# A change to a kernel

A Trainium2 kernel in Tile. Each change is traced through the code before it is run; then its result is given, and at the end why.

## The inputs

From the reference program:

~~~python
D_MODEL = 1024
BATCH = 1
SEQ = 1024
DEPTH = 1
MEM_LEN = 256
M_HEADS = 4
M_DQK = 128
M_DV = 256
CHUNK = 128
CONV_K = 4
D_HEADS = 8
D_HD = 64
D_DV = 2 * D_HD
Q_BLOCK = 128
C_HEADS = 4
C_DQK = 128
C_DV = 256
D_FF = 4 * D_MODEL
N_BRANCH = 3
EPS = 1e-6
M_QK_W = M_HEADS * M_DQK
M_V_W = M_HEADS * M_DV
D_Q_W = D_HEADS * 2 * D_HD
D_V_W = D_HEADS * D_DV
C_Q_W = C_HEADS * C_DQK
C_V_W = C_HEADS * C_DV
IN_SPLIT_SIZES = (M_QK_W, M_QK_W, M_V_W, M_HEADS, M_HEADS, M_V_W, D_Q_W, D_Q_W, D_V_W, C_Q_W)
IN_COLS = sum(IN_SPLIT_SIZES)
kernel_name = 'hybrid_mlstm_diffattn_memxattn_block'
_drawn_inputs = setup_inputs
def setup_inputs(seed: int = 0) -> dict:
    key = jax.random.key(seed)
    ks = iter(jax.random.split(key, 40))
    def nrm(shape, scale):
        return scale * jax.random.normal(next(ks), shape, jnp.float32)
    def gain(shape):
        return 1.0 + nrm(shape, 0.02)
    L = DEPTH
    return {
        'x': nrm((BATCH, SEQ, D_MODEL), 1.0),
        'mem': nrm((BATCH, MEM_LEN, D_MODEL), 1.0),
        'norm_mix_g': gain((L, D_MODEL)),
        'w_in': nrm((L, D_MODEL, IN_COLS), D_MODEL ** -0.5),
        'b_igate': nrm((L, M_HEADS), 0.1),
        'b_fgate': jnp.linspace(3.0, 6.0, M_HEADS, dtype=jnp.float32)[None, :] + nrm((L, M_HEADS), 0.1),
        'conv_w': nrm((L, CONV_K, 2 * M_QK_W), CONV_K ** -0.5),
        'conv_b': nrm((L, 2 * M_QK_W), 0.02),
        'm_norm_g': gain((L, M_V_W)),
        'dq_norm_g': gain((L, D_HD)),
        'dk_norm_g': gain((L, D_HD)),
        'lam_q1': nrm((L, D_HD), 0.1),
        'lam_k1': nrm((L, D_HD), 0.1),
        'lam_q2': nrm((L, D_HD), 0.1),
        'lam_k2': nrm((L, D_HD), 0.1),
        'subln_g': gain((L, D_DV)),
        'cq_norm_g': gain((L, C_DQK)),
        'ck_norm_g': gain((L, C_DQK)),
        'mem_norm_g': gain((L, D_MODEL)),
        'w_mem_kv': nrm((L, D_MODEL, C_Q_W + C_V_W), D_MODEL ** -0.5),
        'w_gate': nrm((L, D_MODEL, N_BRANCH * D_MODEL), D_MODEL ** -0.5),
        'b_gate': nrm((L, N_BRANCH * D_MODEL), 0.02),
        'w_proj_m': nrm((L, M_V_W, D_MODEL), M_V_W ** -0.5),
        'w_proj_d': nrm((L, D_V_W, D_MODEL), D_V_W ** -0.5),
        'w_proj_c': nrm((L, C_V_W, D_MODEL), C_V_W ** -0.5),
        'w_out': nrm((L, D_MODEL, D_MODEL), D_MODEL ** -0.5),
        'norm_mlp_g': gain((L, D_MODEL)),
        'w_up': nrm((L, D_MODEL, D_FF), D_MODEL ** -0.5),
        'w_down': nrm((L, D_FF, D_MODEL), D_FF ** -0.5),
    }
def setup_inputs(seed=0):
    import zlib
    import numpy as np
    out = dict(_drawn_inputs(seed))
    spreads = {}
    factors = {'norm_mix_g': 2.979,
     'b_igate': 64.0,
     'conv_b': 61.391,
     'm_norm_g': 46.861,
     'dq_norm_g': 6.212,
     'dk_norm_g': 6.11,
     'lam_k2': 3.673,
     'subln_g': 34.201,
     'cq_norm_g': 8.0,
     'ck_norm_g': 8.0,
     'mem_norm_g': 8.0,
     'b_gate': 8.0,
     'norm_mlp_g': 8.98}
    for name, (base, spread) in spreads.items():
        noise = np.random.default_rng([zlib.crc32(name.encode()), seed]).standard_normal(out[name].shape)
        drawn = base * np.exp(spread * noise) if base else spread * noise
        out[name] = __import__('jax').numpy.asarray(drawn.astype(out[name].dtype))
    for name, factor in factors.items():
        out[name] = (out[name] * factor).astype(out[name].dtype)
    return out
~~~

## The kernel

This version passes the check below. Parts that the changes do not touch are left out, as marked.

~~~python
import math
from contextlib import ExitStack
import numpy as np
import concourse.bass as bass
import concourse.tile as tile
from concourse import mybir
from concourse.masks import make_identity
F32 = mybir.dt.float32
F32R = mybir.dt.float32r
AF = mybir.ActivationFunctionType
ALU = mybir.AluOpType
AX = mybir.AxisListType
PSUM = bass.MemoryType.PSUM
P = 128
# ... lines 15 to 25 left out
class Banks:
    def __init__(self, enter, name):
        self.pools = [enter(name=f"{name}{i}", bufs=1, space=PSUM) for i in range(8)]
    def tile(self, shape, dt, tag, name):
        return self.pools[int(tag[-1])].tile(shape, dt, tag=tag, name=name)
class Ring:
    def __init__(self, pools, again=0):
        self.pools, self.i, self.again = pools, -1, again
    def tile(self, *a, **k):
        if self.i == self.again - 1:
            self.i, self.again = -1, 0
        self.i += 1
        return self.pools[self.i % len(self.pools)].tile(*a, **k)
# ... lines 39 to 46 left out
class Layer:
    def __init__(self, tc, a, out):
        self.tc, self.nc, self.a, self.out = tc, tc.nc, a, out
        self.V, self.A = InOrder(tc, tc.nc.vector), tc.nc.scalar
        self.n = 0
    def name(self, s):
        self.n += 1
        return f"{s}_{self.n}"
# ... lines 55 to 87 left out
    def load_w(self, src, n, kper):
# ... lines 89 to 91 left out
        for k0 in range(0, nk, kper):
# ... lines 93 to 96 left out
            for i in range(kper):
                out.append((t[:, 0, i * n : (i + 1) * n], t[:, 1, i * n : (i + 1) * n]))
# ... lines 99 to 177 left out
    def mem_kv(self, pool, tmp, xs):
# ... lines 179 to 218 left out
        for g in range(2):
            w = self.load_w(a["wkv"][1 + g], 512, 2)
            yield
# ... lines 222 to 259 left out
    def branch_c(self, pool):
        nc, a = self.nc, self.a
        V = nc.vector
# ... lines 263 to 265 left out
        def stream():
            for t in range(NT):
                ps = self.mm_tile()
                for k in range(NK):
                    s = slice(t * P, (t + 1) * P)
                    self.mm3(ps, (self.hT[:, k, 0, s], self.hT[:, k, 1, s]), w[k], k == 0, k == NK - 1)
                    if k < NK - 1:
                        yield
# ... lines 274 to 281 left out
                yield
            for _ in range(64):
                next(self.gates)
                yield
        def turn(t):
# ... lines 287 to 291 left out
            Q[t].append(qT)
# ... lines 293 to 338 left out
        add = lambda p, f, *x: items.append((p, lambda: f(*x)))
# ... lines 340 to 352 left out
    def gate_load(self, pool=None):
# ... lines 354 to 363 left out
        self.gw.append((t[:, 0], t[:, 1]))
        self.gate_n = n + 1
    def gate_steps(self, runs):
# ... lines 367 to 369 left out
        for run in runs:
            for r in range(run):
# ... lines 372 to 374 left out
                for q in range(4):
# ... lines 376 to 380 left out
                    for k in range(NK):
# ... lines 382 to 385 left out
                        if k < NK - 1:
                            yield
# ... lines 388 to 390 left out
                    yield
# ... lines 392 to 401 left out
    def m_gates(self, pool, gi, gf):
        nc = self.nc
        V = nc.vector
# ... lines 405 to 423 left out
        V.scalar_tensor_tensor(out=s, in0=s, scalar=2.0, in1=u, op0=ALU.mult, op1=ALU.mult)
        V.scalar_tensor_tensor(out=s, in0=f_, scalar=0.0, in1=s, op0=ALU.min, op1=ALU.subtract)
        V.memset(z, 0.0)
        V.tensor_tensor_scan(b, s, z, 0.0, op0=ALU.add, op1=ALU.add)
        V.tensor_sub(aa, i_, b)
        V.tensor_tensor_scan(ca, aa, aa, NEG, op0=ALU.max, op1=ALU.max)
# ... lines 430 to 432 left out
        yield
# ... lines 434 to 442 left out
        yield
# ... lines 444 to 466 left out
        yield
# ... lines 468 to 474 left out
    def branch_m(self, pool, gp, tail, gnext):
        nc, a = self.nc, self.a
        V, G = nc.vector, nc.gpsimd
# ... lines 478 to 490 left out
        def pieces():
            while src:
                d, hd, s, n = src.pop(0)
                d[hd] = []
                for k in range(0, NK, 2):
                    raw = self.rp.tile([P, 528], F32, tag="raw", name=self.name("raw"))
                    nc.sync.dma_start(raw[:, 0 : 2 * n].rearrange("p (k n) -> p k n", k=2), s[:, k : k + 2, :])
                    for i in range(2):
                        t = self.wp.tile([P, 2, 264], F32R, tag="w", name=self.name("w"))
                        self.split(t[:, 0, 0:n], t[:, 1, 0:n], raw[:, i * n : (i + 1) * n])
                        d[hd].append((t[:, 0, 0:n], t[:, 1, 0:n]))
                        yield
# ... lines 503 to 506 left out
        def v_tile(hd, t):
            w, n = wv[hd], 264 if hd == 3 else 256
            ps = self.mm_tile(n)
            for k in range(NK):
                s = slice(t * P, (t + 1) * P)
                self.mm3(ps, (self.hT[:, k, 0, s], self.hT[:, k, 1, s]), w[k], k == 0, k == NK - 1)
                if k < NK - 1:
                    yield
# ... lines 515 to 519 left out
            yield
        def f_tile(w, m, hf, use):
            ps = self.mm_tile()
            s, c = slice(hf * 512, (hf + 1) * 512), slice(m * P, (m + 1) * P)
            for k in range(NK):
                self.mm3(ps, (w[k][0][:, c], w[k][1][:, c]), (self.hT[:, k, 0, s], self.hT[:, k, 1, s]), k == 0, k == NK - 1)
                if k < NK - 1:
                    yield
            use(ps)
            yield
        def conv(hd, hf, j, ps):
# ... lines 531 to 537 left out
            h["pre"].append(x)
# ... lines 539 to 549 left out
            h["cv"].append(c)
# ... lines 551 to 662 left out
        def ogate(hd, hf, ps):
            t_ = pool.tile([P, 512], F32, tag="tho", name=self.name("tho"))
            nc.scalar.activation(t_, ps, AF.Tanh, scale=0.5)
            H[hd, hf]["tho"].append(t_)
        filler = self.gates
        def stream():
            for t in range(NT):
                yield from v_tile(3, t)
            for n in range(8):
                hd, hf = heads[n // 2], n % 2
                H[hd, hf] = {"pre": [], "cv": [], "tho": []}
                for j in range(2):
                    yield from f_tile(wqk[hd], j, hf, lambda ps: conv(hd, hf, j, ps))
                if hd != 3:
                    for i in range(4):
                        yield from v_tile(hd, hf * 4 + i)
                for m in range(2):
                    yield from f_tile(wo[hd], m, hf, lambda ps: ogate(hd, hf, ps))
                if n == 0:
                    for _ in range(32):
                        next(filler)
                        yield
            for i in range(tail * 32):
# ... lines 686 to 688 left out
                yield
# ... lines 690 to 694 left out
        add = lambda p, f, *x: items.append((p, lambda: f(*x)))
# ... lines 696 to 705 left out
        add(96, src.append, (wqk, -1, None, 0)) if False else None
# ... lines 707 to 718 left out
        for n in range(8):
            hd, hf = heads[n // 2], n % 2
            e = Epos[n]
            late = n == 0
# ... lines 723 to 739 left out
    def d_gemm(self, pool, kv, done):
        nc = self.nc
        V = nc.vector
        late = []
        def prep(raws, rr, vh):
# ... lines 745 to 762 left out
            def k_():
# ... lines 764 to 768 left out
                kv.append((qT, kk[:, 0], kk[:, 1], vh, rr))
# ... lines 770 to 788 left out
        yield
        for j in range(16):
# ... lines 791 to 795 left out
            for i in range(4):
                t = hf * 4 + i
                ps = self.mm_tile(384)
                for k in range(NK):
# ... lines 800 to 810 left out
                    while late and late[0][0] <= i * NK + k:
                        late.pop(0)[1]()
                    if k < NK - 1:
                        yield True
# ... lines 815 to 820 left out
                vh.append(v)
                V.tensor_reduce(rr[:, i], scr.rearrange("p (a d) -> p a d", a=4), axis=AX.X, op=ALU.add)
                raws.append(rw)
                yield True
            rl = rr.rearrange("p a b -> p (a b)")
            self.rsqrt_mean(rl, rl, 64, 16)
            late = prep(raws, rr, vh)
            assert j < 4 or done[0] >= (j // 2 - 1) * 8
        for n in range(NK * 4):
            next(self.gates)
            while late and late[0][0] <= n:
                late.pop(0)[1]()
            yield True
    def branch_d(self, pool, sums, gemm, kv, done):
        nc = self.nc
        V = nc.vector
# ... lines 837 to 875 left out
        def combine(s):
            n = (s % 8 + 1) * P
            pe, t8 = info[s]
            V.reciprocal(t8[:, 6:8], t8[:, 4:6])
            V.scalar_tensor_tensor(
                out=t8[:, 7:8], in0=t8[:, 7:8], scalar=t8[:, 4:5], in1=self.nlam, op0=ALU.mult, op1=ALU.mult
            )
            V.scalar_tensor_tensor(
                out=pe[0][:, 0:n], in0=pe[1][:, 0:n], scalar=t8[:, 7:8], in1=pe[0][:, 0:n], op0=ALU.mult, op1=ALU.add
            )
        def turn(s, h2):
# ... lines 887 to 896 left out
            info[s].append(aT)
# ... lines 898 to 921 left out
        def norm(hh, part):
            o = oS[hh]
            if part == 0:
# ... lines 925 to 930 left out
            if part == 1:
                V.tensor_mul(o, o, info["so"].unsqueeze(2).broadcast_to([P, 4, P]))
            if part == 2:
# ... lines 934 to 939 left out
        for n in range(60):
            fill(1)
            if n % 4 == 3:
                next(sums, None)
        for s in range(NS + 4):
# ... lines 945 to 967 left out
            if s < NS:
                fill(1)
                combine(s)
# ... lines 971 to 976 left out
    def h_sums(self, pool):
        nc, V, G = self.nc, self.nc.vector, self.nc.gpsimd
        for kp in range(4):
            b, ts = [], []
            for k in range(2):
                t = pool.tile([P, D], F32, tag=("dpe0", "daT")[kp % 2], name=self.name("hb"))
                V.tensor_add(t, f32(self.hT[:, 2 * kp + k, 0]), f32(self.hT[:, 2 * kp + k, 1]))
                b += [t[:, 0:512], t[:, 512:]]
                ts.append(t)
                yield
            V.tensor_sub(b[1], b[0], b[1])
            G.tensor_sub(b[0], b[2], b[0])
            yield
            V.tensor_sub(b[2], b[2], b[1])
            V.tensor_sub(b[3], b[3], b[2])
            for k in range(2):
                nc.sync.dma_start(self.hcd[kp, k], ts[k])
            yield
    def wino_gates(self, base):
        nc, V, A, G = self.nc, self.nc.vector, self.nc.scalar, self.nc.gpsimd
        one = lambda name, bufs=1: base.enter_context(tc.tile_pool(name=name, bufs=bufs, reuse_waits="tile"))
        tc = self.tc
        gtp, ev, x3, x6 = one("fgt", 2), one("fev", 2), one("fx3"), one("fx6")
        x5, x4, r0, r1, r2 = one("fx5"), one("fx4"), one("fr0"), one("fr1"), one("fr2")
        rr = Ring([r2, r1, r0])
# ... lines 1002 to 1016 left out
        def wsp():
            n = len(W)
            if n < 56:
# ... lines 1020 to 1023 left out
                W.append(t)
                if j == 6:
                    load(2 * u + 3 + kk)
        def x_(q, kp, i):
            if q >= 3:
                return X[q][:, kp, i]
            k, hf = divmod(q + 1, 2)
            return self.hT[:, 2 * kp + k, i, hf * 512 : hf * 512 + 512]
# ... lines 1032 to 1043 left out
        for u in range(4):
# ... lines 1045 to 1049 left out
            for j, (l, q) in enumerate(self.PROD):
                ps = self.mm_tile()
                for kp in range(4):
                    w = W[u * 14 + 2 * j + kp // 2]
                    c = slice(kp % 2 * P, kp % 2 * P + P)
                    self.mm3(ps, (w[:, 0, c], w[:, 1, c]), (x_(q, kp, 0), x_(q, kp, 1)), kp == 0, kp == 3)
                    if kp % 2:
# ... lines 1057 to 1076 left out
                    out(0, u2)
        self.pinned = False
    PROD = ((0, 0), (1, 2), (4, 4), (5, 5), (2, 6), (3, 3), (6, 1))
    def wino_t(self, b, V):
        G = self.nc.gpsimd
        t = self.xtp.tile([P, 4, 512], F32, tag="xt", name=self.name("xts"))
        V.tensor_sub(t[:, 0], b[:, 0], b[:, 1])
        G.tensor_sub(t[:, 2], b[:, 2], b[:, 0])
        V.tensor_sub(t[:, 1], b[:, 2], t[:, 0])
        V.tensor_sub(t[:, 3], b[:, 3], t[:, 1])
        return t
    def wino_x(self, kp, load):
        b = load(kp)
        t = self.wino_t(b, self.nc.vector)
        xo = self.xop[kp].tile([P, 7, 2, 512], F32R, tag="xo", name=self.name("xo"))
        self.split(xo[:, 0:3, 0], xo[:, 0:3, 1], b[:, 1:4])
        self.split(xo[:, 3:7, 0], xo[:, 3:7, 1], t)
        return xo
    def wino_s(self, r):
        G = self.nc.gpsimd
        G.tensor_add(r[:, 4], r[:, 0], r[:, 3])
        G.tensor_sub(r[:, 5], r[:, 4], r[:, 1])
        G.tensor_sub(r[:, 6], r[:, 1], r[:, 0])
        G.tensor_sub(r[:, 7], r[:, 2], r[:, 5])
    def wino_steps(self, srcs, wrp, wop, lead):
        raws, W = [], []
        def raw():
            n = len(raws)
            if n < len(srcs):
                r = wrp.tile([P, 8, P], F32, tag="wraw", name=self.name("wraw"))
                self.nc.sync.dma_start(r[:, 0:4], srcs[n])
                self.wino_s(r)
                raws.append(r)
        def wsp(n, split=self.split2, more=True):
            m = len(W)
            if m < len(srcs) and m <= n + lead:
                wo = wop.tile([P, 7, 2, P], F32R, tag="wo", name=self.name("wo"))
                split(wo[:, :, 0], wo[:, :, 1], raws[m][:, 1:8])
                W.append(wo)
            if more:
                raw()
        return raw, wsp, W
    def wino(self, ws, load, use, first, parts):
        V, A = self.V, self.A
        self.pinned = True
        runs = [(0, (0, 1)), (1, (0, 1, 2, 3)), (0, (2, 3))] + [(u, (0, 1, 2, 3)) for u in range(2, len(ws))]
        raw, wsp, W = self.wino_steps([ws[u][:, kp] for u, kps in runs for kp in kps], self.wrp, self.wop, 3)
        X = {}
        raw()
        wsp(0, self.split)
        X[0] = self.wino_x(0, load)
        wsp(0, self.split)
        X[1] = self.wino_x(1, load)
        X[2] = self.wino_x(2, load)
        raw()
        wsp(0, self.split)
        tl = lambda n: self.ev.tile([P, 512], F32, tag=n, name=self.name(n))
        def combine(ms, psum):
            m1, m2, m6, m7, m4, m5, m3 = ms
            u2, c11, u3, c21 = m1, m2, m7, m4
            if psum:
                u2, c11, u3, c21 = (tl(n) for n in ("u2", "c11", "u3", "c21"))
                A.copy(u2, m1)
            V.tensor_add(c11, u2, m2)
            V.tensor_add(u2, u2, m6)
            V.tensor_add(u3, u2, m7)
            V.tensor_add(c21, u3, m4)
            V.tensor_add(u3, u3, m5)
            V.tensor_add(u2, u2, m5)
            V.tensor_add(u2, u2, m3)
            return u2, c11, u3, c21
        todo = {}
        n = -1
        for r, (u, kps) in enumerate(runs):
            bank = lambda j: f"p{(7 * r + j + 4) % 8}"
            ps = [self.pw.tile([P, 512], F32, tag=bank(j), name=self.name(f"p{j}")) for j in range(7)]
            for kp in kps:
                n += 1
                if n == 2:
                    X[3] = self.wino_x(3, load)
# ... lines 1157 to 1163 stand in the diff
                    for f in todo.pop(n, []):
                        next(f)
            if r == 0:
                part = parts()
                for t, m in zip(part, ps):
                    A.copy(t, m)
                wsp(n)
            elif r == 2:
                for t, m in zip(part, ps):
# ... lines 1173 to 1184 stand in the diff
                g = use(u, cs)
                if r == 1:
                    late = g
                else:
                    for f in todo.pop(n, []):
                        next(f)
                    next(g)
                    todo.setdefault(n + 1, []).append(g)
        for g in sum(todo.values(), []):
            next(g)
        self.nwino = len(runs)
        self.pinned = False
    def k_tiles(self, pool, rawp, src):
        out = []
        for k in range(NK):
            raw = rawp.tile([P, D], F32, tag="kraw", name=self.name("kraw"))
            self.nc.sync.dma_start(raw, src[k])
            t = pool.tile([P, 2, D], F32R, tag="kt", name=self.name("kt"))
            self.split(t[:, 0], t[:, 1], raw)
            out.append(t)
        return out
    def group(self, w, x, use, outer):
        q4 = [(m, hf) for m in range(2) for hf in range(2)]
        def step(ps, m, hf, k):
            c = slice(m * P, (m + 1) * P)
            self.mm3(ps, (w[k][0][:, c], w[k][1][:, c]), (x(k, 0, hf), x(k, 1, hf)), k == 0, k == NK - 1)
        if outer:
            ps = [self.mm_tile() for _ in q4]
            for k in range(NK):
                for p, (m, hf) in zip(ps, q4):
                    step(p, m, hf, k)
            for p, (m, hf) in zip(ps, q4):
                use(m, hf, p)
        else:
            for m, hf in q4:
                p = self.mm_tile()
                for k in range(NK):
                    step(p, m, hf, k)
                use(m, hf, p)
    def tail(self):
        tc, nc, a = self.tc, self.nc, self.a
        V, G = nc.vector, nc.gpsimd
# ... lines 1227 to 1233 stand in the diff
        with ExitStack() as c0:
            E = lambda *x, **k: c0.enter_context(tc.tile_pool(*x, **k))
            one = E(name="tone", bufs=1)
            ones = one.tile([P, P], F32, name="ones")
            G.memset(ones, 1.0)
            rb = one.tile([P, D], F32, name="rb2")
            sp = E(name="ssq", bufs=1)
            ssq = sp.tile([P, D], F32, tag="ssq", name="ssq")
            self.gl = E(name="gl", bufs=2)
            with ExitStack() as c1:
                E = lambda *x, **k: c1.enter_context(tc.tile_pool(*x, **k))
                self.pmm, self.kmm, self.nmm = Banks(E, "pmm2"), 8, 3
                if True:
                    mtp = E(name="mtp", bufs=1)
                    mlp = E(name="mlp", bufs=16)
                    op = E(name="op", bufs=2)
                    hole = E(name="hole", bufs=1).tile([P, 7 * 256], F32, name="hole")
                    V.memset(hole[:, 0:1], 0.0)
                    ysp = Ring([E(name=f"ys{i}", bufs=1) for i in range(9)][::-1])
# ... lines 1253 to 1258 stand in the diff
                        ys = self.k_tiles(ysp, rawp, self.yd[b])
                        for g in range(4):
                            def merge(m, hf, ps):
                                ft = g * 2 + m
                                t = fetch(self.gdr, b * 8 + ft, hf)
                                if bi == 0:
                                    mg[ft, hf] = mlp.tile([P, 512], F32, tag="ml", name=self.name("mg"))
                                o = mg[ft, hf] if bi == 0 else t
                                V.scalar_tensor_tensor(out=o, in0=t, scalar=1.0, in1=ps, op0=ALU.add, op1=ALU.mult)
                                if bi == 1:
                                    G.tensor_add(mg[ft, hf], mg[ft, hf], t)
                                if bi == 2:
                                    V.tensor_add(t, mg[ft, hf], t)
                                    lo[ft, hf] = mlp.tile([P, 512], F32R, tag="ml", name=self.name("ml"))
                                    self.split(hi[ft][hf], lo[ft, hf], t)
                            w = self.load_w(a[("wpm", "wpd", "wpc")[b]][g], 256, 4)
                            self.group(w, lambda k, i, hf: cut(ys[k], i, hf), merge, g == 0)
                    for g in range(4):
                        def res(m, hf, ps):
                            f = g * 2 + m
                            s = slice(hf * 512, (hf + 1) * 512)
                            x = fetch(a["xT"], f, hf)
                            V.scalar_tensor_tensor(out=x, in0=ps, scalar=0.5, in1=x, op0=ALU.mult, op1=ALU.add)
                            nc.sync.dma_start(half(self.x1d, f, hf), x)
                            if f == 0:
                                nc.scalar.activation(ssq[:, s], x, AF.Square)
                            else:
                                q = op.tile([P, 512], F32, tag="sq", name=self.name("sq"))
                                nc.scalar.activation(q, x, AF.Square)
                                G.tensor_add(ssq[:, s], ssq[:, s], q)
                            h = op.tile([P, 512], F32, tag="h2", name=self.name("h2"))
                            nc.scalar.activation(h, x, AF.Copy, scale=self.vec[:, R_MLP + f : R_MLP + f + 1])
                            nc.sync.dma_start(half(self.h2d, f, hf), h)
                        w = self.load_w(a["wout"][g], 256, 4)
                        self.group(w, lambda k, i, hf: lo[k, hf] if i else hi[k][hf], res, g == 0)
            self.pw = Banks(lambda *x, **k: c9.enter_context(tc.tile_pool(*x, **k)), "pw")
            with ExitStack() as c1:
                E = lambda *x, **k: c1.enter_context(tc.tile_pool(*x, **k))
                one_ = lambda n: E(name=n, bufs=1)
                xo2, xo3, wr2, wr3, self.ev, wop1, self.xtp, self.xrp, xo0, xo1, wr0, wr1 = (
                    one_(n)
                    for n in ("xo2", "xo3", "wr2", "wr3", "ev", "wop1", "xtp", "xrp", "xo0", "xo1", "wr0", "wr1")
                )
                wop2 = [one_(f"wop2{i}") for i in range(3)]
                self.xop = (xo0, xo1, xo2, xo3)
                self.wrp, self.wop = Ring([wr0, wr1, wr2, wr3], 2), Ring([wop1, *wop2])
                dp, ap = one_("dgp"), one_("prt")
                def load(kp):
                    b = self.xrp.tile([P, 4, 512], F32, tag="xr", name=self.name("xr"))
                    nc.sync.dma_start(
                        b.rearrange("p (k h) n -> p k (h n)", k=2),
                        self.h2d[2 * kp : 2 * kp + 2].rearrange("k p n -> p k n"),
                    )
                    return b
                def use_up(u, cs):
                    b = self.xrp.tile([P, 4, 512], F32, tag="xr", name=self.name("rq"))
                    for i in (1, 3, 2, 0):
                        hf = i % 2
                        self.V.tensor_mul(cs[i], cs[i], rb[:, hf * 512 : (hf + 1) * 512])
                        self.A.activation(cs[i], cs[i], AF.Relu)
                        self.A.activation(b[:, i], cs[i], AF.Square)
                    self.A.dma_start(self.rd[u, :, 0:3], b[:, 1:4])
                    yield
                    t = self.wino_t(b, self.V)
                    nc.sync.dma_start(self.rd[u, :, 3:7], t)
                    yield
                def rstd():
                    bank = yield
                    ps = self.pw.tile([P, 512], F32, tag=bank, name=self.name("px"))
                    for t in range(NT):
                        self.mm(ps[:, t : t + 1], ssq[:, t * P : (t + 1) * P], ones[:, 0:1], start=True, stop=True)
                    st = dp.tile([P, NT], F32, tag="st", name="st2")
                    V.tensor_copy(st, ps[:, 0:NT])
                    self.rsqrt_mean(st, st, D, NT)
                    bank = yield
                    dg = dp.tile([P, NT, P], F32, tag="dg", name="dg")
                    for t in range(NT):
                        V.tensor_scalar_mul(dg[:, t], self.ident, st[:, t : t + 1])
                    for hf in range(2):
                        bank = yield
                        ps = self.pw.tile([P, 512], F32, tag=bank, name=self.name("px"))
                        for i in range(4):
                            self.mm(ps[:, i * P : (i + 1) * P], ones, dg[:, hf * 4 + i], start=True, stop=True)
                        nc.scalar.copy(rb[:, hf * 512 : (hf + 1) * 512], ps)
                    yield
                rs = rstd()
                next(rs)
                def parts():
                    t = [ap.tile([P, 512], F32, name=f"pt{i}") for i in range(3)]
                    t += [self.gl.tile([P, 512], F32, tag="gl", name=f"pt{i}") for i in (3, 4)]
                    q = sp.tile([P, D], F32, tag="ssq", name="pt5")
                    return t + [q[:, 0:512], q[:, 512:]]
                self.wino([a["wup"][u] for u in range(16)], load, use_up, rs.send, parts)
        self.down()
        c9.close()
    def down(self):
        tc, nc, a = self.tc, self.nc, self.a
        V = nc.vector
        half = lambda d, f, hf: d[f, :, hf * 512 : (hf + 1) * 512]
        with ExitStack() as c1:
            one_ = lambda n: c1.enter_context(tc.tile_pool(name=n, bufs=1))
            def accum(pool, n, pad):
                accs.extend(pool.tile([P, 512], F32, name=f"acc{len(accs) + i}") for i in range(n))
                if pad:
                    pool.tile([P, pad], F32, name=self.name("pad"))
            accs = []
            a0 = one_("acc0")
            accum(a0, 2, 128)
            x01 = one_("dx01")
# ... lines 1368 to 1381 stand in the diff
            xp = (((x00, 0, 3), (x01, 3, 2), (x02, 5, 2)), *(((x, 0, 3), (x, 3, 4)) for x in (x1, x2, x3)))
            acc = [accs[7 * g : 7 * g + 7] for g in range(4)]
            kp = lambda q: q if q < 16 else q - 16
            self.pinned = True
            V, A_ = self.V, self.A
            passes = [(p % 4, tuple(range(p, 4 + p))) for p in range(16)]
            last = len(passes) - 1
            steps = [(g, q) for g, qs in passes for q in qs]
            raw, wsp, W = self.wino_steps([a["wdown"][g][:, kp(q)] for g, q in steps], wr, wo, 2)
            X, use1, use9 = {}, {}, {}
            for n, (g, q) in enumerate(steps):
                use1.setdefault(q, n)
                use9[q] = n
            def xdma(q):
                X[q] = []
                for pool, i, n in xp[q % 4]:
                    t = pool.tile([P, n, 2, 512], F32R, tag=f"x{i}", name=self.name("xd"))
                    nc.sync.dma_start(f32(t[:, :, 1]), self.rd[kp(q), :, i : i + n])
                    X[q].append(t)
            def xsplit(q, parts=(0, 1, 2), split=self.split2):
                for i, t in enumerate(X[q]):
                    if i in parts:
                        split(t[:, :, 0], t[:, :, 1], f32(t[:, :, 1]))
            def operand(q, j):
                for t in X[q]:
                    if j < t.shape[1]:
                        return t[:, j, 0], t[:, j, 1]
                    j -= t.shape[1]
            def side(n):
                wsp(n)
                for q in use1:
                    if q >= 4 and use9[q - 4] == n:
                        xdma(q)
                for q in use1:
                    if q >= 3 and n == use1[q] - 3:
                        xsplit(q, (0,))
                    if q >= 3 and n == use1[q] - 2:
                        xsplit(q, (1, 2))
            xdma(0)
            raw()
            raw()
            xsplit(0, split=self.split)
            wsp(0, self.split, False)
            xdma(1)
            wsp(0, self.split)
            xsplit(1, split=self.split)
            xdma(2)
            wsp(0, self.split)
            xsplit(2, split=self.split)
            xdma(3)
            n = -1
            seen = set()
            for p, (g, qs) in enumerate(passes):
                A = acc[g]
                new = g not in seen
                seen.add(g)
                ps = [
                    self.pw.tile([P, 512], F32, tag=f"p{(7 * (self.nwino + p) + j + 4) % 8}", name=self.name(f"p{j}"))
                    for j in range(7)
                ]
                for run in (qs[0:1], qs[1:2], qs[2:4]) if p == last else [(q,) for q in qs]:
                    for j, (l, x) in enumerate(self.PROD):
                        for i, q in enumerate(run):
                            w = W[n + 1 + i]
                            self.mm3(ps[j], (w[:, l, 0], w[:, l, 1]), operand(q, x), q == qs[0], q == qs[-1])
                    n += len(run)
                    if q != qs[-1]:
                        side(n)
                if new:
                    for j, f, hf in ((1, 0, 1), (6, 0, 0), (4, 1, 1), (5, 1, 0)):
                        nc.sync.dma_start(A[j], half(self.x1d, 2 * g + f, hf))
                    V.tensor_sub(A[6], A[6], A[5])
                if p <= last - 4:
                    for j in range(7):
                        if new and j in (0, 2, 3):
                            A_.copy(A[j], ps[j])
                        else:
                            V.tensor_add(A[j], A[j], ps[j])
                    side(n)
                    if p == last - 4:
# ... lines 1462 to 1489 left out
                else:
                    m1, m2, m6, m7, m4, m5, m3 = ps
                    A_.copy(a1, m1)
                    add(a2, a2, m2)
                    add(a2, a2, a1)
                    o(0, 1, a2)
                    add(a1, a1, m6)
                    add(a6, a6, a1)
                    add(a1, a1, m7)
                    add(a4, a4, a1)
                    add(a4, a4, m4)
                    o(1, 1, a4)
                    add(a7, a7, a1)
                    add(a7, a7, m5)
                    o(1, 0, a7)
                    add(a6, a6, m5)
                    add(a6, a6, m3)
                    o(0, 0, a6)
            self.pinned = False
    def run(self):
        tc, nc = self.tc, self.nc
        with ExitStack() as ctx:
            E = lambda *x, **k: ctx.enter_context(tc.tile_pool(*x, **k))
            self.cp = E(name="consts", bufs=1)
            with tc.tile_pool(name="ctmp", bufs=1) as ctmp, tc.tile_pool(name="ptc", bufs=1, space=PSUM) as self.ptp:
# ... lines 1515 to 1534 left out
            with ExitStack() as c1:
                E1 = lambda *x, **k: c1.enter_context(tc.tile_pool(*x, **k))
                self.pmm = E1(name="pmm", bufs=1, space=PSUM)
                self.ptp = E1(name="ptp", bufs=2, space=PSUM)
                self.psc = E1(name="psc", bufs=2, space=PSUM)
                hp = E1(name="hp", bufs=1)
                self.hT = hp.tile([P, NK, 2, S], F32R, name="hT")
                with ExitStack() as c2:
                    E2 = lambda *x, **k: c2.enter_context(tc.tile_pool(*x, **k))
                    kv = E2(name="kv", bufs=1)
                    self.wp = E2(name="wp", bufs=4)
                    self.rp = E2(name="rp", bufs=3)
                    with tc.tile_pool(name="ptmp", bufs=1) as tmp0, tc.tile_pool(name="ptmp2", bufs=2) as tmp, tc.tile_pool(name="ptmp8", bufs=8) as tmp8:
                        class T:
                            def tile(_, shape, dt, tag, name):
                                p = tmp8 if tag == "xk" else tmp if tag in ("mx", "sq", "r1", "r4") else tmp0
                                return p.tile(shape, dt, tag=tag, name=name)
                        self.phase_x(kv, T())
                    self.gates = self.gate_steps((2, 1, 1, 1, 3))
                    with tc.tile_pool(name="pc", bufs=2) as pc, tc.tile_pool(name="pc1", bufs=1) as pc1, tc.tile_pool(name="pc3", bufs=5) as pc3, tc.tile_pool(name="pc4", bufs=6) as pc4, tc.tile_pool(name="wpc", bufs=8) as self.gwp, tc.tile_pool(name="rpc", bufs=2) as self.grp:
                        class T2:
                            def tile(_, shape, dt, tag, name):
                                p = {"cpe": pc4, "cpT": pc3, "cscr": pc1, "gt": pc1, "cqT": pc1}.get(tag, pc)
                                return p.tile(shape, dt, tag=tag, name=name)
# ... lines 1559 to 1561 left out
                gnext = cg.enter_context(tc.tile_pool(name="wgn", bufs=8, side="right"))
                with ExitStack() as c2:
                    E2 = lambda name, bufs: c2.enter_context(tc.tile_pool(name=name, bufs=bufs, reuse_waits="tile"))
# ... lines 1565 to 1567 left out
                        def tile(_, shape, dt, tag, name):
                            p = pm3 if tag == "pre" else pm if tag in ("tho", "cv", "Ch", "C", "hss", "den") else pm1
                            return p.tile(shape, dt, tag=tag, name=name)
                    self.gpool, self.gwp, self.grp = T3(), self.wp, self.rp
                    self.branch_m(T3(), gm, 1, gnext)
                with tc.tile_pool(name="wpg", bufs=13, reuse_waits="tile") as self.wp, tc.tile_pool(name="rpg", bufs=3, reuse_waits="tile") as self.rp:
                    self.gwp, self.grp = self.wp, self.rp
                    with ExitStack() as c3:
                        E3 = lambda name, bufs: c3.enter_context(tc.tile_pool(name=name, bufs=bufs, reuse_waits="tile"))
# ... lines 1577 to 1586 left out
                            def tile(_, shape, dt, tag, name):
                                tag = "dscr2" if tag == "gt" else tag
                                p = {
                                    "draw": pd5, "drr": pdv, "dv": pdv2, "dk": self.pd4, "dpe1": pdm, "daT": pd3, "dst": pd3,
                                    "dscr": pds, "dsg": pds, "dscr2": pdy, "y": pdy, "doS": pdo, "dso": pdo,
                                }.get(tag, pd)
                                return p.tile(shape, dt, tag=tag, name=name)
# ... lines 1594 to 1597 left out
                        sums = self.h_sums(self.gpool)
                        for n in range(32):
                            next(self.gates)
                            if n % 2 == 0:
                                next(sums)
                        cg.close()
                        self.pd4 = E3("pd4", 4)
                        self.branch_d(T4(), sums, gemm, kv, done)
# ... lines 1606 to 1649 left out
def kernel(**inputs):
    import concourse.bacc as bacc
    from concourse.bass_utils import run_bass_kernel_spmd
# ... lines 1653 to 1664 left out
~~~

## The check

Each version is built for the chip and then run in the instruction-level simulator with its race detector on. The run must end, and the outputs must be finite and agree with the reference within bounds. A version can fail by a data race, a semaphore race, a deadlock, NaN or inf, wrong values, a read of memory that it has not written, or a refusal by the build. The simulator fills memory that was never written with NaN and refuses most reads of bytes that still belong to an earlier tile. Tile gives a tile its slot at its first write; tiles of one tag take their slots in the order in which the code first writes them, while other ready work may be reordered; a deadlock over slots is found when the kernel is built.

## Change 1, to the kernel above

~~~diff
--- before.py
+++ after.py
@@ -1157,7 +1157,7 @@
                 w, x = W[n], X[kp]
                 for j, (l, q) in enumerate(self.PROD):
                     self.mm3(ps[j], (w[:, l, 0], w[:, l, 1]), (x[:, q, 0], x[:, q, 1]), kp == kps[0], kp == kps[-1])
-                    if (r, kp, j) in ((0, 1, 1), (1, 1, 6), (1, 2, 6), (1, 3, 3)):
+                    if (r, kp, j) in ((0, 1, 2), (1, 1, 3), (1, 2, 3), (1, 3, 3)):
                         first(bank(7))
                 if kp != kps[-1]:
                     wsp(n)
@@ -1173,12 +1173,15 @@
                     V.tensor_add(t, t, m)
                 wsp(n)
                 def whole():
-                    c = combine(part, False)
-                    yield
-                    yield from use(0, c)
+                    m1, m2, m6, m7, m4, m5, m3 = part
+                    for sums in (((m2, m1), (m1, m6), (m7, m1)), ((m4, m7), (m7, m5)), ((m1, m5), (m1, m3))):
+                        for o, i in sums:
+                            V.tensor_add(o, o, i)
+                        yield
+                    yield from use(0, (m1, m2, m7, m4))
                 next(late)
                 g = whole()
-                todo.update({n + 1: [late], n + 3: [g], n + 5: [g], n + 8: [g]})
+                todo.update({n + 1: [late], **{n + i: [g] for i in (6, 10, 14, 18, 22)}})
             else:
                 cs = combine(ps, True)
                 wsp(n)
@@ -1227,7 +1230,7 @@
         half = lambda d, f, hf: d[f, :, hf * 512 : (hf + 1) * 512]
         cut = lambda t, i, hf: t[:, i, hf * 512 : (hf + 1) * 512]
         def fetch(d, f, hf):
-            t = self.gl.tile([P, 512], F32, tag="gl", name=self.name("gl"))
+            t = gls.tile([P, 512], F32, tag="gl", name=self.name("gl"))
             nc.sync.dma_start(t, half(d, f, hf))
             return t
         c9 = ExitStack()
@@ -1253,6 +1256,7 @@
                     rawp = E(name="yrp", bufs=2)
                     self.rp = E(name="rp2", bufs=2)
                     self.wp = E(name="wp2", bufs=4)
+                    gls = Ring([self.gl, E(name="gl2", bufs=2)])
                     hi = [[mtp.tile([P, 512], F32R, name=f"mh{k}_{hf}") for hf in range(2)] for k in range(NK)]
                     mg, lo = {}, {}
                     for bi, b in enumerate((2, 0, 1)):
@@ -1368,14 +1372,14 @@
             x3 = one_("dx3")
             a1 = one_("acc1")
             accum(a1, 14, 0)
-            x02 = one_("dx02")
+            wr = [one_("dwr0"), one_("dwr1")]
             a2 = one_("acc2")
             accum(a2, 4, 0)
-            wr = [one_("dwr2")]
+            wr.append(one_("dwr2"))
             a3 = one_("acc3")
             accum(a3, 8, 768)
             x1, x2 = one_("dx1"), one_("dx2")
-            wr = Ring([one_("dwr0"), one_("dwr1")] + wr)
+            x02, wr = one_("dx02"), Ring(wr)
             wo = Ring([one_(f"dwo{i}") for i in range(3)])
             x00 = one_("dx00")
             accs = accs[2:] + accs[:2]
~~~

### Trace

1. The diff, hunk by hunk.
   - H1: the trigger points of `first(bank(7))` move from j = 1, 6, 6, 3 to j = 2, 3, 3, 3. It touches PSUM tags p3 and p2.
   - H2: `whole()` splits the sums of `part` into groups and its later calls move in `todo`. It touches the `part` tiles, `xr` in `xrp` (bufs=1) and `xt` in `xtp` (bufs=1).
   - H3: `fetch` takes its tile from `gls`.
   - H4: `gls = Ring([self.gl, E(name="gl2", bufs=2)])`, which adds 2 × 2 KiB inside c1.
   - H5: in `down`, pools dwr0, dwr1 and dx02 change places, and the `wr` ring order becomes dwr0, dwr1, dwr2.

2. H1, count and banks. `bank(j)` is p(7r+j+4)%8. For r=0 the seven tiles use p4, p5, p6, p7, p0, p1, p2, and bank(7) is p3. For r=1 they use p3, p4, p5, p6, p7, p0, p1, and bank(7) is p2.
   The calls are (0,1,2), (1,1,3), (1,2,3), (1,3,3), four in number. `rstd` is primed once and has four `bank = yield` points: the statistic, the diagonal, then two halves. Four sends match, and the last stops at the closing `yield`.

3. H1, order. Does the statistic's px in p3 come before run 1's first write of p3? The send occurs in run 0, kp 1, before any run-1 matmul, so px is the earlier tile in the tag.
   Is p2 free for the halves? Run 0's j=6 tile in p2 is emptied by `A.copy(t, m)` after run 0, in code before run 1's sends. `rb` is filled at (1,3,3), before the first `use_up`, which follows run 1. `ssq` is read by the first send, before `parts()` allocates pt5 over it. This hunk orders properly.

4. H2, arithmetic. The old `combine(part, False)` has u2=m1, c11=m2, u3=m7, c21=m4. Its sums are m2+=m1, m1+=m6, m7+=m1, m4+=m7, m7+=m5, m1+=m5, m1+=m3. The new tuples give the same pairs in the same sequence, and the result (m1, m2, m7, m4) is the same tuple. Values are unchanged.

5. H2, number of calls. The groups are three: (m2,m1),(m1,m6),(m7,m1); then (m4,m7),(m7,m5); then (m1,m5),(m1,m3). Each ends in a `yield`, and `use_up` has two more, so five calls are legal. The keys are n+6, 10, 14, 18, 22, also five, so there is no StopIteration.

6. H2, concrete numbers. `n` starts at -1. Run 0 covers n=0,1; run 1 covers 2..5; run 2 covers 6,7. At the update n=7, so late is called at 8 and g0 at 13, 17, 21, 25, 29. Run 3 is 8..11, run 4 is 12..15, run 5 is 16..19, run 6 is 20..23, run 7 is 24..27 and run 8 is 28..31. There are 64 steps in all, so every key is met. Ordinary generators get their first call at a run's end (11, 15, 19, 23, 27) and their second at 12, 16, 20, 24, 28. No key is overwritten.

7. H2, the life of `xr`. `use_up` makes `b = self.xrp.tile(... tag="xr" ...)` in its first part and reads it in its second through `self.wino_t(b, self.V)`. With g0:
   - calls at 13, 17, 21 only add into `part`;
   - the call at 25 creates b0 and writes it by `self.A.activation(b[:, i], cs[i], AF.Square)`;
   - the call at 29 runs `wino_t(b0)`.
   Between them, at n=27, run 7 ends: `next(g)` creates b7 under the same tag. At n=28 comes `wino_t(b7)`, and only at 29 `wino_t(b0)`.
   `xrp` is `one_("xrp")`, one slot. b7's first write must therefore await the last reader of b0.

8. Can `wino_t(b0)` be moved ahead to free the slot? `wino_t` also takes `self.xtp.tile(... tag="xt" ...)` with bufs=1. In code t7 (n=28) is first written before t0 (n=29), and tiles of one tag are first written in code order. Every write of t7 reads b7 or an earlier part of t7: `V.tensor_sub(t[:, 0], b[:, 0], b[:, 1])` and `G.tensor_sub(t[:, 2], b[:, 2], b[:, 0])`.
   The chain is: b7's Square awaits b0's release; that awaits `wino_t(b0)`, which writes t0; t0 awaits t7; t7 awaits b7. This closes a cycle.
   `self.V` is also an `InOrder` wrapper, whose body is left out; the `xt` order alone suffices.

9. Did the old spacing have the same cycle? The calls were at 10, 12, 15. At 11 b3 is created; at 12 b0 is created, and then `wino_t(b3)` follows. b0 awaits b3's reader, but that reader needs neither b0 nor t0. `wino_t(b0)` is at 15, popped before `next(g)` creates b4. No cycle existed. The new gap of 4 from 25 to 29 necessarily crosses a run end.

10. H3 and H4. `gls` is assigned before the first `merge` calls `fetch`, and the closure finds it in `tail`. Every `fetch` is inside c1. `parts` takes pt3 and pt4 directly from `self.gl`, which lives in c0. The fetched tiles are written by their DMA before use. For space, 4 KiB is added to the merge stage. The constants, the body of `load_w` and the builder's limit are left out, so no total can be formed.

11. H5. The pool sizes are unchanged: x02 holds j 5..6 in a [P,2,2,512] tile, and `xp` still names (x02, 5, 2). The `wr` ring of three one-slot pools only starts at another pool. The total is the same, and placement changes only which old regions are waited for. Nothing here reads by address.

12. Weighing. The arithmetic, PSUM turns and ring pools hold. The fault is the single `xr` slot held from n=25 to n=29 across run 7's end, with `xt` order forcing the later `wino_t` to precede the one that would free it. It depends on no timing, so the forecast is a slot deadlock found while the kernel is built. A lack of space from `gl2` is the lesser, unproven risk.

Verdict before the run: it deadlocks (chance of passing: 4 in 100).

### Result

The version deadlocked.

~~~text
DeadlockException: Deadlock detected!
Tile wraw_2683_16893 (needed by I-16894, InstDMACopy from kernel.py::1107) is waiting for a slot of tag 'wraw' of pool 'wr2' (bufs=1); all of that tag's slots are held by wraw_2661_16728.
Tile wraw_2693_16944 (needed by I-16945, InstDMACopy from kernel.py::1107) is waiting for a slot of tag 'wraw' of pool 'wr3' (bufs=1); all of that tag's slots are held by wraw_2671_16779.
Tile xd_2872_18349 (needed by I-18350, InstDMACopy from kernel.py::1403) is waiting for a slot of tag 'x0' of pool 'dx00' (bufs=1); all of that tag's slots are held by xd_2848_18250.
Tile wraw_2696_16980 (needed by I-16981, InstDMACopy from kernel.py::1107) is waiting for a slot of tag 'wraw' of pool 'wr0' (bufs=1); all of that tag's slots are held by wraw_2674_16815.
Tile rq_2662_16734 (needed by I-16737, InstActivation from kernel.py::1323) is waiting for a slot of tag 'xr' of pool 'xrp' (bufs=1); all of that tag's slots are held by rq_2653_16648.
Tile wraw_2698_17010 (needed by I-17011, InstDMACopy from kernel.py::1107) is waiting for a slot of tag 'wraw' of pool 'wr1' (bufs=1); all of that tag's slots are held by wraw_2677_16851.
Tile u2_2678_16878 (needed by I-16882, InstTensorCopy from kernel.py::1139) is waiting for a slot of tag 'u2' of pool 'ev' (bufs=1); all of that tag's slots are held by u2_2656_16713.
If the tiles on a line above must be live at the same time, raise bufs= for their tag or give some of them another tag.
  line 1665, in kernel: with tile.TileContext(nc) as tc:
~~~

## Trying a fix

Steps 7 and 8 found it: rq_2662 is run 7's b7, and rq_2653, holding the one slot of `xr`, is b0; the other lines queue behind. A repair must bring g0's fifth call before b7, so 22 becomes 20, giving n=27.

~~~diff
--- before.py
+++ after.py
@@ -1182,5 +1182,5 @@
                 next(late)
                 g = whole()
-                todo.update({n + 1: [late], **{n + i: [g] for i in (6, 10, 14, 18, 22)}})
+                todo.update({n + 1: [late], **{n + i: [g] for i in (6, 10, 14, 18, 20)}})
             else:
                 cs = combine(ps, True)
~~~

Calls at 25 and 27 lie inside run 7. b6 is read at 24, b0 is made at 25, and at 27 `todo.pop` runs `wino_t(b0)` before `next(g)` makes b7, so both `xr` and `xt` turn over in order. The count stays five, with no space added. What remains is a second fault in the moved pools of `down` or in `gls`, hidden until now; neither shows one in the printed lines. Chance of passing: 86 in 100.

The patched version passed the check.

The pass confirms that bringing the fifth call to 27 removes the cycle; it does not prove the moved `first` calls or pools singly, and the patched version was not run on a chip. The patch cures the fault for the check. It gives up only the even gap of four before the last call. Moving the fourth call to 28, with the fifth left at 29, would likely serve too, but was not run; so "must" in the try is too strong.

## Why change 1 failed

The check's text gives the order: tiles of one tag are first written as the code writes them. Where a tag has one slot, the tile that holds it must also be released before the next tile of the tag is first written. Here `xr` went to b0 before b7, while `xt` had to go to t7 before t0; t7 reads b7, and b0 is held until `wino_t(b0)`, which writes t0, has read it. The messages name only the `xr` half; the other half follows from the code order, and what `InOrder` adds to it is not shown, as its body is left out. Before the change, `todo.pop` at step 15 ran run 0's `wino_t` ahead of run 4's `next(g)`, so both tags passed from one run to the next in one order.

On a chip. The build stops while the instructions are being ordered, so no program exists and nothing reaches a chip.

The trace in hindsight. Steps 7 and 8 decided it.

Step 11 is false where it says that the `wr` ring "only starts at another pool". Before, `Ring([one_("dwr0"), one_("dwr1")] + wr)` ran dwr0, dwr1, dwr2; afterwards `Ring(wr)` has the same order and the same first pool. Only the placement of the pools moved. Step 1 likewise wrongly lists that order as a change.

Step 10's space doubt rested on left-out lines. The patched version keeps `gl2`, the reordered pools, the moved `first` calls and the split sums, and together they pass this check. No second fault showed.

To carry over. When a generator's calls are rescheduled by step number, list every taking and last read of its one-slot tags together with those of the generators interleaved with it. Check that no other taking of the tag falls between a tile's first write and last read when something keeps that last read behind the other taking, such as the order of a second tag's first writes, which holds whatever that tag's number of slots.
